# A change to a kernel

A Trainium2 kernel in Tile. Each change is traced through the code before it is run; then its result is given, and at the end why.

## The inputs

From the reference program:

~~~python
D_MODEL = 1024
BATCH = 1
SEQ = 256
DEPTH = 2
N_MIXERS = 3
N_HEADS = 8
HEAD_DIM = D_MODEL // N_HEADS
ROT_DIM = HEAD_DIM // 4
ROPE_THETA = 500000.0
MOBA_BLOCK = 256
MOBA_TOPK = 3
Q_CHUNK = 16
POOL_WINDOWS = (2, 4, 8, 16)
N_POOL_GROUPS = len(POOL_WINDOWS)
POOL_GROUP_DIM = D_MODEL // N_POOL_GROUPS
CONV_WIDTH = 3
D_FF = 4 * D_MODEL
NORM_EPS = 1e-6
NEG_INF = -1e30
DEPTH_2 = 1
N_MEM = 256
SSD_EXPAND = 2
D_INNER = SSD_EXPAND * D_MODEL
SSD_HEAD_DIM = 64
SSD_HEADS = D_INNER // SSD_HEAD_DIM
SSD_GROUPS = 4
SSD_STATE = 128
CONV_WIDTH_2 = 4
SSD_CHUNK = 128
XBC_DIM = D_INNER + 2 * SSD_GROUPS * SSD_STATE
MLA_HEADS = 16
QK_NOPE_DIM = 64
QK_ROPE_DIM = 32
QK_HEAD_DIM = QK_NOPE_DIM + QK_ROPE_DIM
V_HEAD_DIM = 64
Q_LORA_RANK = 384
KV_LORA_RANK = 256
ROPE_THETA_2 = 10000.0
Q_BLOCK = 128
XA_HEADS = 4
XA_HEAD_DIM = D_MODEL // XA_HEADS
N_EXPERT_GROUPS = 4
EXPERTS_PER_GROUP = 8
N_EXPERTS = N_EXPERT_GROUPS * EXPERTS_PER_GROUP
TOP_K = 2
D_EXPERT = 256
def setup_inputs(seed=0):
    out = dict(first_inputs(seed))
    for name, value in second_inputs(seed + 1).items():
        if name != "x":
            out[name + "_2"] = value
    return out
def setup_inputs(seed=0):
    import zlib
    import numpy as np
    out = dict(_drawn_inputs(seed))
    spreads = {}
    factors = {'conv_b_2': 2.972,
     'ssd_norm_2': 3.568,
     'q_a_norm_2': 5.51,
     'kv_a_norm_2': 8.0,
     'norm_xattn_2': 8.0,
     'norm_mem_2': 8.0,
     'norm_moe_2': 3.189,
     'b_router_group_2': 6.037,
     'b_router_expert_2': 7.08,
     'norm_final_2': 2.809}
    for name, (base, spread) in spreads.items():
        noise = np.random.default_rng([zlib.crc32(name.encode()), seed]).standard_normal(out[name].shape)
        drawn = base * np.exp(spread * noise) if base else spread * noise
        out[name] = jnp.asarray(drawn.astype(out[name].dtype))
    for name, factor in factors.items():
        out[name] = (out[name] * factor).astype(out[name].dtype)
    return out
~~~

## The kernel

This version passes the check below. Parts that the changes do not touch are left out, as marked.

~~~python
import heapq
import math
from contextlib import ExitStack
import numpy as np
import concourse.bass as bass
import concourse.bacc as bacc
import concourse.tile as tile
from concourse import mybir
from concourse.bass_utils import run_bass_kernel_spmd as _run
F32 = mybir.dt.float32
F32R = mybir.dt.float32r
BF16 = mybir.dt.bfloat16
I32 = mybir.dt.int32
AF = mybir.ActivationFunctionType
OP = mybir.AluOpType
AX = mybir.AxisListType
PSUM = bass.MemoryType.PSUM
D = 1024
NB = -float(2.0 ** 100)
EPS = 1e-6
# ... lines 21 to 112 left out
def make_consts(inp):
# ... lines 114 to 131 left out
    c.add("pri", row(np.array([4, 3, 2, 1, 8, 7, 6, 5, 4, 3, 2, 1], np.float32)))
# ... lines 133 to 135 left out
    c.add("pgrp", row(np.arange(4, dtype=np.float32)))
# ... lines 137 to 147 left out
class Any:
    def __getattr__(self, _):
# ... lines 150 to 152 left out
    def __getitem__(self, _):
# ... lines 154 to 171 left out
class Stream:
# ... lines 173 to 184 left out
    def _slot(self, used, col):
        for r in self.rings:
            if sum(1 for u in used if u is r) < r[col]:
                return r
        return None
    def _dmas(self):
        while self.di < len(self.order):
            r = self._slot([u for _, u in self.raw], 2)
            if r is None:
                return
            _, w, o = self.order[self.di]
# ... lines 196 to 199 left out
    def split(self):
        while self.live and self.live[0][0].done:
            self.live.pop(0)
        r = self._slot([u for _, u, _ in self.live], 3)
        if r is None or self.si == len(self.order):
# ... lines 205 to 207 left out
        t, _ = self.raw.pop(0)
        hi = r[0].tile([128, CH], F32R, name="whi" + r[1], bufs=r[3])
        lo = r[0].tile([128, CH], F32R, name="wlo" + r[1], bufs=r[3])
        self.nc.scalar.activation(hi[:, :w], t[:, :w], AF.Copy)
        self.nc.vector.tensor_tensor(lo[:, :w], t[:, :w], hi[:, :w].bitcast(F32), op=OP.subtract)
# ... lines 213 to 216 left out
    def trickle(self, clk):
        while self.order is not None and clk >= self.due and self.split():
            self.due = max(self.due, clk - self.slack) + self.pace
    def get(self, key, w):
        if self.order is None:
# ... lines 222 to 226 left out
        while self.si <= i:
            assert self.split()
        return next(c for c, _, k in self.live if k == i)
class Handle:
    done = False
class Sched:
# ... lines 233 to 243 left out
    def _step(self):
        due, _, gen, h = heapq.heappop(self.heap)
        self.clk = max(self.clk, due)
        try:
            self.push(self.clk + next(gen), gen, h)
# ... lines 249 to 251 left out
    def pump(self):
        while self.heap and self.heap[0][0] <= self.clk:
            self._step()
    def wait(self, *hs):
        while not all(h.done for h in hs):
            self._step()
    def main(self, *gens):
        for g in gens:
            for _ in g:
                self.pump()
                self.stream.trickle(self.clk)
class XT:
    def __init__(self, sch, hi, lo, mod=8):
        self.sch, self.hi, self.lo, self.mod, self.need, self.rms = sch, hi, lo, mod, {}, {}
    def _wait(self, k, t):
        h = self.need.get((k // 4, t))
        if h is not None and not h.done:
            self.sch.wait(h)
    def tok(self, k, t):
        self._wait(k, t)
        ts = slice(t * 128, t * 128 + 128)
        return self.hi[:, k, ts], self.lo[:, k, ts]
    def all(self, k):
        self._wait(k, 0)
        self._wait(k, 1)
        return self.hi[:, k, :], self.lo[:, k, :]
(R_MIX0, R_MLP0, R_MIX1, R_PSC, R_MLP1, R_FIN, R_MIX2, R_QKV, R_SSD0, R_SSD1, R_XA, R_MEM, R_MOE, R_FIN2) = range(14)
def build(nc, tc, dram, coff, order, dump=None):
    V, A, G, T_ = nc.vector, nc.scalar, nc.gpsimd, nc.tensor
    real = order is not None
    mark = getattr(dump, "mark", lambda n: None) if real else (lambda n: None)
    if real and hasattr(dump, "wrap"):
        T_ = dump.wrap(T_)
    es = ExitStack()
    def pool(name, stack=None):
        cm = tc.tile_pool(name=name, bufs=1, reuse_waits="tile")
        return (stack or es).enter_context(cm)
    sb = pool("sb")
    pp = es.enter_context(tc.tile_pool(name="pp", bufs=1, space=PSUM))
    es.enter_context(tc.manual_schedule())
    S = Stream(nc, sb, dram["wst"], order)
    sch = Sched(S)
    def dmp(name, ap):
        if dump is not None and real:
            dump(nc, name, ap)
    def mm(out, a, b, start, stop, n, f32=False):
        T_.matmul(out, a, b, start=start, stop=stop)
        sch.clk += (4 * max(n, 60) if f32 or n < 256 else n) / 2400.0
    def tr(out, in_):
        T_.transpose(out, in_, ident)
        sch.clk += 0.11
    def mm3(out, a, b, n, first, last):
        mm(out, a[0], b[0], first, False, n)
        mm(out, a[0], b[1], False, False, n)
        mm(out, a[1], b[0], False, last, n)
    ncst = max(o + n for o, n in coff.values())
    x = sb.tile([128, 2, D], F32, name="x")
    for t in range(2):
        nc.sync.dma_start(x[:, t, :], dram["x"][:, t, :])
    def load_row(i):
        r = sb.tile([128, D], F32, name="row", bufs=2)
        G.dma_start(r, dram["rows"][i])
        return r
    row0 = sb.tile([128, D], F32, name="row", bufs=2)
    A.dma_start(row0, dram["rows"][R_MIX0])
    cst = sb.tile([128, ncst], F32, name="cst")
    A.dma_start(cst, dram["cst"])
    posi = sb.tile([128, 4], I32, name="posi")
    A.dma_start(posi, dram["pos"])
    if real:
        S._dmas()
    def C(name, a=0, b=None):
        o, n = coff[name]
        return cst[:, o + a:o + (n if b is None else b)]
    ident = sb.tile([128, 128], F32, name="ident")
    G.memset(ident, 1.0)
    G.affine_select(ident, ident, pattern=[[-1, 128]], compare_op=OP.is_equal, fill=0.0, base=0, channel_multiplier=1)
    identb = sb.tile([128, 128], BF16, name="identb")
    def w_ps():
        return pp.tile([128, 512], F32, name="psw", bufs=4)
    def a_ps():
        return pp.tile([128, 512], F32, name="psa", bufs=4)
    def acc4():
        return [[a_ps(), a_ps()], [a_ps(), a_ps()]]
    def t2():
        return sb.tile([128, 512], F32, name="t2", bufs=6)
    def small(w=8, nm="sml", b=16):
        return sb.tile([128, w], F32, name=nm, bufs=b)
    HS = [slice(0, 512), slice(512, 1024)]
# ... lines 341 to 358 stand in the diff
            tr(p[:, i * 128:i * 128 + 128], src[:, i * 128:i * 128 + 128])
        pv = p[:, :nk * 128].rearrange("p (k t) -> p k t", k=nk)
        ts = slice(t * 128, t * 128 + 128)
        h = dst.hi[:, k0:k0 + nk, ts]
        A.activation(h, pv, AF.Copy)
        V.tensor_tensor(dst.lo[:, k0:k0 + nk, ts], pv, h.bitcast(F32), op=OP.subtract)
    def split_ps(p, hi, lo):
        A.activation(hi, p, AF.Copy)
        V.tensor_tensor(lo, p, hi.bitcast(F32), op=OP.subtract)
    def proj_tok(keys, nk, N, xt, evac, bank=None, tfirst=False):
        p = [(bank or a_ps)(), (bank or a_ps)()]
        if tfirst:
            cs_ = []
            for t in range(2):
                k = 0
                for j, (key, kp) in enumerate(keys):
                    if t == 0:
                        cs_.append(S.get(key, kp * N))
                    c = cs_[j]
                    for i in range(kp):
                        mm3(p[t][:, :N], xt.tok(k, t), c.col(i, N), N, k == 0, k == nk - 1)
                        k += 1
                        yield
                    c.done = t == 1
                evac(t, p[t][:, :N])
            return
        k = 0
        for key, kp in keys:
            c = S.get(key, kp * N)
            for t in range(2):
                for i in range(kp):
                    mm3(p[t][:, :N], xt.tok(k + i, t), c.col(i, N), N, k + i == 0, k + i == nk - 1)
                    yield
                if k + kp == nk:
                    evac(t, p[t][:, :N])
            c.done = True
            k += kp
    def proj_feat(keys, nk, xt, evac, halves=False):
        def part(o, c, ks):
            for k in ks:
                w = c.col(k, 128)
                xh, xl = xt.all(k)
                mm(o, w[0], xh, k == 0, False, 256)
                mm(o, w[1], xh, False, False, 256)
                mm(o, w[0], xl, False, k == nk - 1, 256)
                if k % 2:
                    yield
        for j in range(0, len(keys), 2):
            if halves and j == 0:
                cs_ = [S.get(keys[i], nk * 128) for i in range(2)]
                ps = [w_ps(), w_ps()]
                for ks in (range(0, nk // 2), range(nk // 2, nk)):
                    for c, p in zip(cs_, ps):
                        yield from part(p[:, 0:256], c, ks)
                for c in cs_:
                    c.done = True
                evac(j, [p[:, 0:256] for p in ps])
                continue
            p = w_ps()
            for i in range(2):
                c = S.get(keys[j + i], nk * 128)
                yield from part(p[:, i * 256:i * 256 + 256], c, range(nk))
                c.done = True
            evac(j, [p])
    def outer(keys, ks, nk, xt, acc):
        for key, k in zip(keys, ks):
            c = S.get(key, 1024)
            for t in range(2):
                for n in range(2):
                    mm3(acc[t][n], xt.tok(k % xt.mod, t), c.col(n, 512), 512, k == 0, k == nk - 1)
                    yield
            c.done = True
    def outer_tail(keys, ks, nk, xts, acc, after):
        cs_ = []
        for t in range(2):
            for n in range(2):
                for j, (k, xt) in enumerate(zip(ks, xts)):
                    if len(cs_) == j:
                        cs_.append(S.get(keys[j], 1024))
                    c = cs_[j]
# ... lines 439 to 443 left out
    use = {}
    def acquire(nm, n):
        while use.get(nm, 0) >= n:
            yield 0.4
        use[nm] = use.get(nm, 0) + 1
    def free(nm):
        use[nm] -= 1
    def causal_head(atp, q, k, v, dk, dv, b0, scale, put):
# ... lines 452 to 458 left out
        A.copy(o[:dk, :], p[:dk, :])
# ... lines 460 to 466 left out
        V.scalar_tensor_tensor(sm, p[:, :384], scale, C("mask"), OP.mult, OP.add)
        nm = small()
        V.tensor_reduce(nm[:, 0:1], sm[:, 0:128], AX.X, OP.max, negate=True)
        V.tensor_reduce(nm[:, 1:2], sm[:, 128:384], AX.X, OP.max, negate=True)
        A.activation(sm[:, 0:128], sm[:, 0:128], AF.Exp, bias=nm[:, 0:1], accum_out=nm[:, 2:3])
        A.activation(sm[:, 128:384], sm[:, 128:384], AF.Exp, bias=nm[:, 1:2], accum_out=nm[:, 3:4])
        yield 2.4
        V.reciprocal(nm[:, 4:6], nm[:, 2:4])
# ... lines 475 to 483 left out
        A.copy(o, p[:, :384])
# ... lines 485 to 490 left out
    def rope(rt, cs_, heads):
        m = sb.tile([128, 2, 4, 32], F32, name="rp", bufs=2)
        mc, ms = m[:, 0, :heads, :], m[:, 1, :heads, :]
        for i, o in ((0, mc), (1, ms)):
            c = cs_[:, i, :].unsqueeze(1).to_broadcast([128, heads, 16])
            for us in (slice(0, 16), slice(16, 32)):
                V.tensor_tensor(o[:, :, us], rt[:, :, us], c, OP.mult)
        V.tensor_tensor(rt[:, :, 0:16], mc[:, :, 0:16], ms[:, :, 16:32], OP.subtract)
        V.tensor_tensor(rt[:, :, 16:32], mc[:, :, 16:32], ms[:, :, 0:16], OP.add)
    cs = sb.tile([128, 2, 2, 2, 16], F32, name="cs")
    def rope_tables(tp_):
# ... lines 502 to 507 left out
        for t in range(2):
            for s in range(2):
                V.tensor_scalar(ang[:, t * 4 + s * 2:t * 4 + s * 2 + 2, :],
                                C("freq", s * 16, s * 16 + 16).unsqueeze(1).to_broadcast([128, 2, 16]),
# ... lines 512 to 542 left out
    def pre_norm(t, n, row, r, fin=None):
        def chain():
            xs = t2()
            V.tensor_tensor(xs, x[:, t, HS[n]], row[:, HS[n]], OP.mult)
            sq_acc(x[:, t, HS[n]], 512, r[:, t * 8 + n:t * 8 + n + 1])
            yield 1.5
            transp(xs, 4, X0, n * 4, t)
        def rchain():
            rsqrt(r[:, t * 8 + 2:t * 8 + 3], r[:, t * 8:t * 8 + 1], D, r[:, t * 8 + 1:t * 8 + 2])
# ... lines 552 to 566 left out
    def qk_ev(i, qk):
        def f(t, p):
            sch.wait(X0.rms[t])
            A.activation(qk[:, t, :], p, AF.Copy, scale=r0[:, t * 8 + 2:t * 8 + 3])
# ... lines 571 to 574 left out
    def l0_proj(i):
# ... lines 576 to 580 left out
        yield from proj_tok([(("v", i, c), 4) for c in range(2)], 8, 256, X0,
                            lambda t, p: A.activation(v[:, t, :], p, AF.Copy, scale=r0[:, t * 8 + 2:t * 8 + 3]))
        hands[i] = []
        for h in range(2):
            sl = lambda b, h=h: (lambda t: qk[:, t, b + h * 128:b + h * 128 + 128])
# ... lines 586 to 588 left out
            hands[i].append(sch.spawn(causal_head(bp, sl(0), sl(256), lambda t, h=h: v[:, t, h * 128:h * 128 + 128],
# ... lines 590 to 614 left out
    def resid(acc, t, n, scale=None):
        xs = x[:, t, HS[n]]
        if scale is None:
            V.tensor_tensor(xs, acc[t][n], xs, OP.add)
        else:
            V.scalar_tensor_tensor(xs, acc[t][n], scale, xs, OP.mult, OP.add)
# ... lines 621 to 629 left out
    def mlp(l, after):
        acc = acc4()
        hs = {}
        def ev(j, ps):
            r = t2()
# ... lines 635 to 642 left out
            V.tensor_tensor(hl.rearrange("p k t -> p (k t)"), r, hf.bitcast(F32), op=OP.subtract)
            hs[j] = XT(sch, hh, hl, 2)
        for j in range(0, 32, 2):
            yield from proj_feat([("up", l, j), ("up", l, j + 1)], 8, X0, lambda _, ps, j=j: ev(j, ps), halves=j == 0)
# ... lines 647 to 657 left out
    xn = lp.tile([128, 2, D], F32, name="xn")
    G.dma_start(xn, dram["mem"])
    band = lp.tile([128, 4 * 384 + 1024], F32, name="band")
    G.dma_start(band, dram["band"])
    r2 = small(16, "rp2", 1)
    xn_h = {}
    def full_norm(src, row, dst, r, t):
        for n in range(2):
            sq_acc(src(n), 512, r[:, n:n + 1])
        yield 1.2
        rsqrt(r[:, 2:3], r[:, 0:1], D, r[:, 1:2])
        for n in range(2):
            V.scalar_tensor_tensor(dst(n), src(n), r[:, 2:3], row[:, HS[n]], OP.mult, OP.mult)
    def mem_norm(dst, mem, row):
        def chain(t):
            r = small()
            xs = [t2(), t2()]
            yield from full_norm(lambda n: mem[:, t, HS[n]], row, lambda n: xs[n], r, t)
# ... lines 676 to 685 left out
    def after_m0(acc, t, n):
        resid(acc, t, n, r1[:, t * 8 + 3:t * 8 + 4])
        if n:
            xn_h[t] = sch.spawn(full_norm(lambda n: x[:, t, HS[n]], row_p, lambda n: xn[:, t, HS[n]],
                                          r2[:, t * 8:t * 8 + 3], t))
    row_k = lp.tile([128, D], F32, name="rowk")
    G.dma_start(row_k, dram["rows"][R_MEM])
# ... lines 693 to 695 left out
    def kproj(i):
        def ev(_, ps):
            kT = lp.tile([128, 512], F32, name="kT0", bufs=2)
            A.copy(kT, ps[0])
            G.dma_start(dram["kts"][:, i * 512:i * 512 + 512], kT)
        return proj_feat([("xk", 2 * i), ("xk", 2 * i + 1)], 8, X2, ev)
    row_s = load_row(R_PSC)
    row_m = lp.tile([128, D], F32, name="rowm")
    G.dma_start(row_m, dram["rows"][R_MLP1])
    def band_mm(t):
        for hf in range(2):
# ... lines 707 to 717 left out
            o = t2()
            iv = band[:, 1536 + hf * 512:2048 + hf * 512].rearrange("p (g t) -> p g t", g=2)[:, :, t * 128:t * 128 + 128]
            V.tensor_tensor(o.rearrange("p (g k t) -> p g k t", g=2, k=2), p.rearrange("p (g k t) -> p g k t", g=2, k=2),
                            iv.unsqueeze(2).to_broadcast([128, 2, 2, 128]), OP.mult)
# ... lines 722 to 724 left out
            A.activation(hi, ov, AF.Copy)
            V.tensor_tensor(X0.lo[:, hf * 4:hf * 4 + 4, ts], ov, hi.bitcast(F32), op=OP.subtract)
# ... lines 727 to 729 left out
    def pool_mm(t, c):
# ... lines 731 to 737 left out
        o = t2()
        V.tensor_tensor(o, p, row_s[:, HS[c]], OP.mult)
        V.tensor_tensor(x[:, t, HS[c]], x[:, t, HS[c]], o, OP.add)
# ... lines 741 to 755 left out
    def after_m1(acc, t, n):
        resid(acc, t, n, r3[:, t * 8 + 3:t * 8 + 4])
        o = t * 8
        xs = x[:, t, HS[n]]
        sq_acc(xs, 512, r4[:, o + n:o + n + 1])
        V.tensor_tensor(xs, xs, row_f[:, HS[n]], OP.mult)
        sq_acc(xs, 512, r4[:, o + 2 + n:o + 3 + n])
        if n:
            def chain():
# ... lines 765 to 767 left out
                V.tensor_scalar(c(6), c(5), EPS, D * EPS * EPS, OP.mult, OP.add)
                V.scalar_tensor_tensor(c(6), c(2), c(6), c(3), OP.add, OP.add)
                rsqrt(c(7), c(6), D, eps=0.0)
                us = []
                for m in range(2):
                    u = t2()
                    V.scalar_tensor_tensor(u, x[:, t, HS[m]], c(7), row_x[:, HS[m]], OP.mult, OP.mult)
# ... lines 775 to 778 left out
            def rchain():
                c = lambda i: r4[:, o + i:o + i + 1]
                rsqrt(c(4), c(5), D)
# ... lines 782 to 787 left out
    def m1():
        for i, _ in enumerate(mlp(1, after_m1)):
# ... lines 790 to 799 left out
    ymla = bp.tile([128, 2, D], F32, name="ymla")
# ... lines 801 to 809 left out
    def lora_norm(src, d, row, dst, t):
        def chain():
            r = small()
            sq_acc(src, d, r[:, 0:1])
            yield 1.0
            rsqrt(r[:, 1:2], r[:, 0:1], d)
            xs = t2()[:, :d]
            V.scalar_tensor_tensor(xs, src, r[:, 1:2], row, OP.mult, OP.mult)
# ... lines 818 to 820 left out
    def g1_ev(t, p):
        A.copy(g1t[:, t, :], p)
        lora_norm(g1t[:, t, 0:384], 384, row_q[:, 0:384], qaT, t)
        G.tensor_copy(kpe[:, t, :], g1t[:, t, 416:448])
        rope(kpe[:, t, :].unsqueeze(1), cs[:, t, 1], 1)
    def g2_ev(t, p):
        A.copy(ckv[:, t, :], p)
        lora_norm(ckv[:, t, :], 256, row_q[:, 384:640], kvT, t)
    def z_proj(n):
        return proj_tok([(("z", n, c), 2) for c in range(4)], 8, 512, X0,
                        lambda t, p: A.copy(zt[:, t, n * 512:n * 512 + 512], p))
    mq, mh = {}, {}
    def mla_proj(hg):
# ... lines 834 to 838 left out
        def evq(t, p):
            A.copy(q[:, t, :, :], p.rearrange("p (h e) -> p h e", e=96))
            rope(q[:, t, :, 64:96], cs[:, t, 1], 4)
        def evk(t, p):
            A.copy(k[:, t, :, 0:64], p[:, 0:256].rearrange("p (h e) -> p h e", e=64))
            A.copy(v[:, t, :], p[:, 256:512])
            G.tensor_copy(k[:, t, :, 64:96], kpe[:, t, :].unsqueeze(1).to_broadcast([128, 4, 32]))
# ... lines 846 to 859 left out
    def mixgen(*parts):
        left = []
        for g, n in parts:
            for i, _ in enumerate(g):
                yield
                if n is not None and i + 1 >= n:
# ... lines 866 to 878 left out
    def some(n):
        for _ in range(n):
            try:
                next(zg)
# ... lines 883 to 890 left out
    tri = C("tri")
# ... lines 892 to 898 left out
    for t in range(2):
        for n in range(2):
            A.copy(ymla[:, t, HS[n]], acc[t][n])
# ... lines 902 to 913 left out
    ep = pool("s1", s1_)
    def ssd_setup():
        V.tensor_copy(selr, C("selq"))
        for j in range(4):
            V.tensor_scalar(maskb[:, j, :], tri, -1.0, -NB, OP.add, OP.mult)
        u, e, s, z = [ep.tile([128, 2, 32], F32, name="sp%d" % i) for i in range(4)]
        V.tensor_tensor(u, g1t[:, :, 384:416], C("dtb").unsqueeze(1).to_broadcast([128, 2, 32]), OP.add)
        V.scalar_tensor_tensor(e, u, -1.0, u, OP.mult, OP.max)
        A.activation(e, e, AF.Exp, scale=-1.0)
        av = small(32, "av", 1)
        A.activation(av, C("alog"), AF.Exp)
        yield 1.5
        V.tensor_single_scalar(z, e, 2.0, OP.add)
        V.reciprocal(z, z)
# ... lines 928 to 936 left out
        V.scalar_tensor_tensor(adt, dt, -1.0, av.unsqueeze(1).to_broadcast([128, 2, 32]), OP.mult, OP.mult)
        ones = ep.tile([128, 128], F32, name="ones")
# ... lines 939 to 946 left out
        A.copy(acf, p[:, 0:64])
        V.tensor_single_scalar(nac, ac, -1.0, OP.mult)
        A.activation(ea1, ac[:, 1, :], AF.Exp)
        V.tensor_tensor(w0, p[:, 64:96], ac[:, 0, :], OP.subtract)
        A.activation(w0, w0, AF.Exp)
# ... lines 952 to 955 left out
        Rf = t2().rearrange("p (j t) -> p j t", j=4)
        for j in range(4):
            V.tensor_scalar(Rf[:64, j, :], p[:64, 0:128], C("m4", j, j + 1)[:64], None, OP.mult)
        V.tensor_copy(Rh[:64], Rf[:64])
        V.tensor_tensor(Rl[:64], Rf[:64], Rh[:64].bitcast(F32), op=OP.subtract)
# ... lines 961 to 965 left out
    def xbc_ev(c0):
        def chain(p):
            acs = []
            for i in range(2):
                ch = c0 + i
                pi = p[:, i * 256:i * 256 + 256]
                cw = lambda k: C("cw", ch * 4 + k, ch * 4 + k + 1)
                ac = ep.tile([128, 256], F32, name="cva", bufs=6)
                A.activation(ac, pi, AF.Identity, bias=C("cb", ch, ch + 1), scale=cw(3))
                acs.append(ac)
            for i in range(2):
                ch = c0 + i
                pi = p[:, i * 256:i * 256 + 256]
                cw = lambda k: C("cw", ch * 4 + k, ch * 4 + k + 1)
# ... lines 980 to 1010 left out
    ep = pool("s2", s2_)
# ... lines 1012 to 1015 left out
    b64 = lambda ap: ap.unsqueeze(2).to_broadcast([128, 8, 64])
    h64 = lambda ap: ap.rearrange("p (h e) -> p h e", e=64)
    def ssd_group(g):
# ... lines 1019 to 1026 left out
        bt = ep.tile([128, 384], F32, name="bt", bufs=2)
        A.copy(bt, p[:, 0:384])
        yield 2.0
        for c in range(2):
            Ms = []
            if c:
                yield from acquire("xw", 1)
                xw = ep.tile([128, 512], F32, name="xw", bufs=1)
                G.tensor_tensor(h64(xw), h64(xtk[:, 0, gs]), b64(w0[:, g8]), OP.mult)
            for q in range(2):
# ... lines 1037 to 1039 left out
                sq = selr[:64, c * 8 + hq // 4:c * 8 + hq // 4 + 1].to_broadcast([64, 128])
# ... lines 1041 to 1043 left out
                M = ep.tile([128, 512], F32, name="M", bufs=3)
                for j in range(4):
                    js = slice(j * 128, j * 128 + 128)
                    A.activation(M[:, js], p[:, js], AF.Exp, bias=nac[:, c, hq + j:hq + j + 1])
# ... lines 1048 to 1053 left out
            if c == 1:
# ... lines 1055 to 1058 left out
                st = ep.tile([128, 512], F32, name="st", bufs=1)
                A.copy(st, p)
            yield from acquire("y", 2)
            y = ep.tile([128, 512], F32, name="y", bufs=2)
            G.tensor_tensor(h64(y), h64(xtk[:, c, gs]), b64(C("dsk")[:, g8]), OP.mult)
# ... lines 1064 to 1072 left out
            if c == 1:
# ... lines 1074 to 1077 left out
                o = t2()
# ... lines 1079 to 1084 left out
            rsqrt(r[:, 1:2], r[:, 0:1], 512)
            V.scalar_tensor_tensor(y, y, r[:, 1:2], row_n[g // 2][:, HS[g % 2]], OP.mult, OP.mult)
            yield 2.5
            while g >= 2 and not so_done.get(g - 2):
# ... lines 1089 to 1091 left out
    def ssd_all():
        for g in range(4):
# ... lines 1094 to 1096 left out
            while g >= 1 and not ssd_h[g - 1].done:
# ... lines 1098 to 1100 left out
    def gate_ev(n, dst, y):
        def f(t, p):
            if y is None:
                A.activation(dst[:, t, HS[n]], p, AF.Sigmoid)
            else:
                s = t2()
                A.activation(s, p, AF.Sigmoid)
                V.tensor_tensor(y[:, t, HS[n]], y[:, t, HS[n]], s, OP.mult)
# ... lines 1109 to 1112 left out
    def so(g):
        while g not in ssd_h:
# ... lines 1115 to 1131 left out
    def merge(acc, t, n):
        def chain():
            m = t2()
            V.tensor_tensor(m, acc[t][n], sig[:, t, HS[n]], OP.mult)
            V.tensor_tensor(m, m, ymla[:, t, HS[n]], OP.add)
# ... lines 1137 to 1141 left out
    mem = ap_.tile([128, 2, D], F32, name="mem")
    G.dma_start(mem, dram["mem"])
# ... lines 1144 to 1147 left out
    G.dma_start(kT.rearrange("p k t -> p (k t)"), dram["kts"])
# ... lines 1149 to 1154 left out
    def after_mix(t, n):
        resid(acc2, t, n)
        if n:
            def chain():
                r = small()
                us = [t2(), t2()]
                yield from full_norm(lambda n: x[:, t, HS[n]], row_x, lambda n: us[n], r, t)
# ... lines 1162 to 1184 left out
    for n in range(2):
        sch.main(proj_tok([(("xv", n, c), 2) for c in range(4)], 8, 512, memT,
                          lambda t, p, n=n: A.copy(vm[:, t, HS[n]], p)))
# ... lines 1188 to 1193 left out
    def xa_head(h):
# ... lines 1195 to 1200 left out
        V.tensor_reduce(nm[:, 0:2], p.rearrange("p (t m) -> p t m", t=2), AX.X, OP.max)
        V.tensor_single_scalar(nm[:, 0:2], nm[:, 0:2], -1.0 / 16.0, OP.mult)
        sm = ap_.tile([128, 512], F32, name="xsm", bufs=2)
        for t in range(2):
            A.activation(sm[:, t * 256:t * 256 + 256], p[:, t * 256:t * 256 + 256], AF.Exp, bias=nm[:, t:t + 1],
                         scale=1.0 / 16.0, accum_out=nm[:, 2 + t:3 + t])
        V.reciprocal(nm[:, 4:6], nm[:, 2:4])
        for t in range(2):
            V.tensor_scalar(sm[:, t * 256:t * 256 + 256], sm[:, t * 256:t * 256 + 256], nm[:, 4 + t:5 + t], None, OP.mult)
        yield 4.5
        p = w_ps()
        for m in range(2):
            for t in range(2):
                tr(p[:, m * 256 + t * 128:m * 256 + t * 128 + 128], sm[:, t * 256 + m * 128:t * 256 + m * 128 + 128])
        pT = ap_.tile([128, 512], F32, name="xpT", bufs=1)
        A.copy(pT, p)
        yield 1.8
        p = w_ps()
        for c in range(2):
            for m in range(2):
                mm(p[:, c * 256:c * 256 + 256], vm[:, m, (2 * h + c) * 128:(2 * h + c) * 128 + 128],
                   pT[:, m * 256:m * 256 + 256], m == 0, m == 1, 256, True)
        split_ps(p, X2.hi[:, 2 * h:2 * h + 2, :].rearrange("p k t -> p (k t)"),
                 X2.lo[:, 2 * h:2 * h + 2, :].rearrange("p k t -> p (k t)"))
    mark("xq")
    for h in range(4):
        sch.main(xq_proj(h))
    mark("xo")
    acc3 = acc4()
    for h in range(2):
        sch.wait(b2h[h])
        sch.main(outer([("xo", 2 * h), ("xo", 2 * h + 1)], [2 * h, 2 * h + 1], 8, X2, acc3))
    sch.wait(b2h[2], b2h[3])
    row_e = load_row(R_MOE)
    th, tl_ = [r.rearrange("p (t d) -> p t d", t=2) for r in Rt[0:2]]
    tTf = zt[:, :, 0:1024].rearrange("p t (k f) -> p t k f", k=8)
    rw = g1t[:, 0, 0:288]
    G.dma_start(rw, dram["rw"])
    lg = sb.tile([128, 2, 36], F32, name="lg")
    cin = sb.tile([128, 2, 9], F32, name="cin")
    re = small(16, "rs", 2)
    lg_h = {}
    def route_pre(t, n):
        resid(acc3, t, n)
        def chain():
            xs = t2()
            V.tensor_tensor(xs, x[:, t, HS[n]], row_e[:, HS[n]], OP.mult)
            sq_acc(x[:, t, HS[n]], 512, re[:, t * 8 + n:t * 8 + n + 1])
            yield 1.5
            p = w_ps()
            for i in range(4):
                tr(p[:, i * 128:i * 128 + 128], xs[:, i * 128:i * 128 + 128])
            A.copy(tTf[:, t, n * 4:n * 4 + 4, :], p.rearrange("p (k t) -> p k t", k=4))
            if n:
                rsqrt(cin[:, t, 8:9], re[:, t * 8:t * 8 + 1], D, re[:, t * 8 + 1:t * 8 + 2])
            A.activation(th[:, t, HS[n]], xs, AF.Copy)
            V.tensor_tensor(tl_[:, t, HS[n]], xs, th[:, t, HS[n]].bitcast(F32), op=OP.subtract)
            if n:
                yield 1.0
                q = w_ps()
                for k in range(8):
                    mm(q[:, 0:36], tTf[:, t, k, :], rw[:, k * 36:k * 36 + 36], k == 0, k == 7, 36, True)
                V.scalar_tensor_tensor(lg[:, t, :], q[:, 0:36], cin[:, t, 8:9], C("rb"), OP.mult, OP.add)
        lg_h[t, n] = sch.spawn(chain())
    mark("xotail")
    S.due = 1e9
    sch.main(outer_tail([("xo", k) for k in range(4, 8)], list(range(4, 8)), 8, [X2] * 4, acc3, route_pre))
    mark("route")
    sch.wait(*lg_h.values())
    dmp("x_xa", x)
    xa.close()
    b2.close()
    me = ExitStack()
    ep = pool("me", me)
    S.extend(ep, 6, 1)
    if real:
        S._dmas()
    cnt = [0]
    def e2(w):
        cnt[0] += 1
        return ep.tile([128, 2, w], F32, name="r%d" % cnt[0])
    def bc2(ap, w):
        return ap.to_broadcast([128, 2, w])
    stri = ep.tile([128, 128], F32, name="stri")
# ... lines 1285 to 1302 stand in the diff
    mm(pos[:, 4:8], stri, og[:, 1, :], False, True, 4, True)
    mm(pos[:, 8:12], ones, og[:, 0, :], True, False, 4, True)
    mm(pos[:, 8:12], ones, og[:, 1, :], False, True, 4, True)
    off = e2(4)
    V.tensor_scalar(off, og, 1024.0, -1024.0, OP.mult, OP.add)
    eg = e2(4)
    V.tensor_tensor(eg, gl, bc2(m, 4), OP.subtract)
    A.activation(eg, eg, AF.Exp)
    sg = e2(4)
    V.tensor_tensor(sg, pos[:, 0:8].rearrange("p (t g) -> p t g", t=2), og, OP.mult)
    V.tensor_tensor(sg, sg, off, OP.add)
    sel = ep.tile([128, 2, 512], F32R, name="sel")
    for t in range(2):
        V.tensor_tensor(sel[:, t, :].rearrange("p (g j) -> p g j", g=4),
                        C("iota").unsqueeze(1).to_broadcast([128, 4, 128]),
                        sg[:, t, :].unsqueeze(2).to_broadcast([128, 4, 128]), OP.is_equal)
    mark("gather")
    xgh = [Rt[2].rearrange("p (k s) -> p k s", k=4), ep.tile([128, 4, 512], F32R, name="xgh")]
    xgl = [Rt[3].rearrange("p (k s) -> p k s", k=4), ep.tile([128, 4, 512], F32R, name="xgl")]
    def xg(k, a, w):
        return xgh[k // 4][:, k % 4, a:a + w], xgl[k // 4][:, k % 4, a:a + w]
    S.due, S.pace, S.slack = sch.clk, 1.0, 0.0
    def gather(sl, w):
        for k in range(8):
            S.trickle(sch.clk)
            ks = slice(k * 128, k * 128 + 128)
            for src, d, eng in zip((th, tl_), xg(k, 0, w), (A, V)):
                p = w_ps()
                for t in range(2):
                    mm(p[:, :w], src[:, t, ks], sl[:, t, :w], t == 0, t == 1, w)
                if eng is A:
                    A.copy(d, p[:, :w])
                else:
# ... lines 1336 to 1370 stand in the diff
    V.tensor_single_scalar(cn[:, 4:8], cn[:, 0:4], 128.5, OP.is_gt)
    V.tensor_reduce(cn[:, 0:1], cn[:, 4:8], AX.X, OP.add)
    V.tensor_tensor(cn[:, 4:8], cn[:, 4:8], C("pgrp"), OP.mult)
    V.tensor_reduce(cn[:, 1:2], cn[:, 4:8], AX.X, OP.add)
    V.tensor_copy(cni, cn[:, 0:2])
    selT = ep.tile([128, 4, 256], F32R, name="selT")
    cS = ep.tile([128, 4, 9], F32, name="cS")
    def slots(sl, g):
        p = w_ps()
        for t in range(2):
            tr(p[:, t * 128:t * 128 + 128], sl[:, t, :].bitcast(F32))
        for t in range(2):
            mm(p[:, 256:265], sl[:, t, :].bitcast(F32), cin[:, t, :], t == 0, t == 1, 9, True)
        A.copy(selT[:, g, :], p[:, 0:256])
        A.copy(cS[:, g, 8:9], p[:, 264:265])
        V.tensor_scalar(cS[:, g, 0:8], p[:, 256:264], cS[:, g, 8:9], None, OP.mult)
    def act_chain(p, comb, rms, out):
        s = ep.tile([128, 256], F32, name="es", bufs=2)
        A.activation(s, p[:, 0:256], AF.Silu, scale=rms)
        V.scalar_tensor_tensor(s, p[:, 256:512], comb, s, OP.mult, OP.mult)
        yield 2.6
        q = w_ps()
        for k in range(2):
            tr(q[:, k * 128:k * 128 + 128], s[:, k * 128:k * 128 + 128])
        ah = ep.tile([128, 2, 128], F32R, name="ah", bufs=2)
        al = ep.tile([128, 2, 128], F32R, name="al", bufs=2)
        split_ps(q[:, 0:256].rearrange("p (k t) -> p k t", k=2), ah, al)
        out.extend([ah, al])
    def gate_up(p, c, ck, xh):
        for i in range(2):
            mm3(p, xh(2 * c + i), ck.col(i, 512), 512, c + i == 0, c == 3 and i == 1)
    def down(yac, a, k, ck, first, last):
        for n in range(2):
            mm3(yac[n], (a[0][:, k, :], a[1][:, k, :]), ck.col(n, 512), 512, first and k == 0, last and k == 1)
    def scatter(yac, sT, after=None):
        sp = []
        for n in range(2):
            yh = ep.tile([128, 512], F32R, name="yh", bufs=2)
            yl = ep.tile([128, 512], F32R, name="yl", bufs=2)
            split_ps(yac[n], yh, yl)
            sp.append((yh, yl))
        yield 1.5
        for t in range(2):
            for n in range(2):
                p = w_ps()
                ts = slice(t * 128, t * 128 + 128)
                mm(p, sT[:, ts], sp[n][0], True, False, 512)
                mm(p, sT[:, ts], sp[n][1], False, True, 512)
                xs = x[:, t, HS[n]]
                V.tensor_tensor(xs, p, xs, OP.add)
                if after is not None:
                    after(t, n)
                yield 0.6
    row_o = load_row(R_FIN2)
# ... lines 1425 to 1440 stand in the diff
    def expert(e):
        g = e // 8
        if e % 8 == 0:
            st["y", g] = [a_ps(), a_ps()]
        p = w_ps()
        xh = lambda k: xg(k, g * 128, 128)
        for c in range(4):
            ck = S.get(("gu", e, c), 1024)
            gate_up(p, c, ck, xh)
            ck.done = True
            yield
            if c == 3 and e:
                finish(e - 1)
                yield
        a = []
        if e < 4:
            slots(sel[:, :, e * 128:e * 128 + 128], e)
        st["a", e] = (a, sch.spawn(act_chain(p, cS[:, g, e % 8:e % 8 + 1], cS[:, g, 8:9], a)))
    def finish(e):
        g = e // 8
        a, h = st.pop(("a", e))
        sch.wait(h)
        cks = []
        first, last = e % 8 == 0, e % 8 == 7
        for n, k in ([(0, 0), (0, 1), (1, 0), (1, 1)] if last else [(0, 0), (1, 0), (0, 1), (1, 1)]):
            if len(cks) == k:
                cks.append(S.get(("ed", e, k), 1024))
            mm3(st["y", g][n], (a[0][:, k, :], a[1][:, k, :]), cks[k].col(n, 512), 512, first and k == 0, last and k == 1)
            cks[k].done = n == 1
        if last:
            st["s", g] = sch.spawn(scatter(st.pop(("y", g)), selT[:, g, :], after_moe if g == 3 else None),
                                   0.0 if g == 3 else 2.0)
    for e in range(32):
# ... lines 1474 to 1479 stand in the diff
    rg = nc.values_load(cni[0:1, 1:2], min_val=0, max_val=3)
    with tc.If(rc > 0):
        sel2 = sel[:, :, 0:128]
        slot = e2(1)
        V.tensor_reduce(slot, sg, AX.X, OP.max)
        for t in range(2):
            V.tensor_single_scalar(slot[:, t, :], slot[:, t, :], -128.0, OP.add)
            V.tensor_scalar(sel2[:, t, :], C("iota"), slot[:, t, :], None, OP.is_equal)
        gather(sel2, 128)
        slots(sel2, 0)
        yac = [a_ps(), a_ps()]
        def dyn(off):
            raw = sb.tile([128, CH], F32, name="raw", bufs=RB)
            hi = sb.tile([128, CH], F32R, name="whi", bufs=HB)
            lo = sb.tile([128, CH], F32R, name="wlo", bufs=HB)
            nc.sync.dma_start(raw, dram["wex"][bass.ds(rg, 1), off].rearrange("a p n -> p (a n)") if real else 0)
            A.activation(hi, raw, AF.Copy)
            V.tensor_tensor(lo, raw, hi.bitcast(F32), op=OP.subtract)
            return Chunk(hi, lo)
        for e in range(8):
            p = w_ps()
            for c in range(4):
                gate_up(p, c, dyn(e * 6 + c), lambda k: xg(k, 0, 128))
            a = []
            for _ in act_chain(p, cS[:, 0, e:e + 1], cS[:, 0, 8:9], a):
                pass
            for k in range(2):
# ... lines 1507 to 1512 stand in the diff
    return S
def prepare(inputs):
    c, cst = make_consts(inputs)
    rec = build(Any(), Any(), {k: Any() for k in ("wst", "cst", "x", "pos", "band", "rows", "mem", "wex", "out", "kts", "rw")},
                c.off, None).rec
    h = Host(inputs)
    g = h.g
    moe = [("gu", e, i) if i < 4 else ("ed", e, i - 4) for e in range(32) for i in range(6)]
    lay = [(k, w) for k, w in rec if k[0] not in ("gu", "ed")] + [(k, 1024) for k in moe]
    offs, parts, o = {}, [], 0
    for key, w in lay:
        a = np.ascontiguousarray(h.chunk(key))
        assert a.shape == (128, w), (key, a.shape, w)
        parts.append(a.reshape(-1))
        offs[key] = o
        o += a.size
    order = [(k, w, offs[k]) for k, w in rec]
    assert sorted(offs) == sorted(k for k, _ in rec)
    exo = offs["gu", 0, 0]
    wst = np.concatenate(parts)
    tm = lambda a: np.ascontiguousarray(np.asarray(a).reshape(2, 128, -1).transpose(1, 0, 2))
    pos = np.stack([np.asarray(g["positions"])[0].reshape(2, 128), np.asarray(g["positions_2"])[0].reshape(2, 128)], axis=1)
    pos = np.ascontiguousarray(pos.reshape(4, 128).T).astype(np.int32)
    vecs = [g["norm_mix"][0], g["norm_mlp"][0], g["norm_mix"][1], g["pool_scale"][0], g["norm_mlp"][1], g["norm_final"],
            g["norm_mix_2"][0], np.concatenate([g["q_a_norm_2"][0], g["kv_a_norm_2"][0], np.zeros(384, np.float32)]),
            g["ssd_norm_2"][0, :1024], g["ssd_norm_2"][0, 1024:], g["norm_xattn_2"][0], g["norm_mem_2"][0],
            g["norm_moe_2"][0], g["norm_final_2"]]
    rows = np.stack([np.broadcast_to(np.asarray(v).reshape(1, D), (128, D)) for v in vecs])
    arrays = {"wst": wst, "cst": cst, "x": tm(g["x"]), "pos": pos, "band": make_band(),
              "rows": np.ascontiguousarray(rows), "mem": tm(g["mem_2"]),
              "rw": np.ascontiguousarray(_blk(h.router, 0, 8, 0, 36))}
    return c, order, exo, arrays
def kernel(**inputs):
    c, order, exo, arrays = prepare(inputs)
    nc = bacc.Bacc("TRN2", target_bir_lowering=False, num_devices=1)
    dram = {}
    for k, a in arrays.items():
        dram[k] = nc.dram_tensor(k + "_d", a.shape, mybir.dt.from_np(a.dtype), kind="ExternalInput").ap()
    dram["wex"] = dram["wst"][exo:].rearrange("(g n p c) -> g n p c", g=4, n=48, p=128)
    dram["kts"] = nc.dram_tensor("kts_d", (128, 2048), F32, kind="Internal").ap()
    dram["out"] = nc.dram_tensor("out_d", (256, D), F32, kind="ExternalOutput").ap()
    with tile.TileContext(nc) as tc:
        build(nc, tc, dram, c.off, order)
    r = _run(nc, [{k + "_d": a for k, a in arrays.items()}], core_ids=[0])
    return r.results[0]["out_d"].reshape(1, 256, D)
~~~

## The check

Each version is built for the chip and then run in the instruction-level simulator with its race detector on. The run must end, and the outputs must be finite and agree with the reference within bounds. A version can fail by a data race, a semaphore race, a deadlock, NaN or inf, wrong values, a read of memory that it has not written, or a refusal by the build. The simulator fills memory that was never written with NaN and refuses most reads of bytes that still belong to an earlier tile. Tile gives a tile its slot at its first write; tiles of one tag take their slots in the order in which the code first writes them, while other ready work may be reordered; a deadlock over slots is found when the kernel is built.

## Change 1, to the kernel above

~~~diff
--- before.py
+++ after.py
@@ -341,18 +341,26 @@
     def sq_acc(src, d, out):
         jk = sb.tile([128, 512], BF16, name="jk", bufs=1)
         A.activation(jk[:, :d], src, AF.Square, accum_out=out)
-    def rsqrt(y, ss, d, ss2=None, eps=EPS):
+    def rsqrt_ops(y, ss, d, ss2=None, eps=EPS):
         w = small()
         v, vh, h = w[:, 0:1], w[:, 1:2], w[:, 2:3]
         if ss2 is not None:
             V.tensor_tensor(v, ss, ss2, OP.add)
             ss = v
+            yield
         V.tensor_scalar(v, ss, 1.0 / d, eps, OP.mult, OP.add)
+        yield
         V.tensor_single_scalar(vh, v, -0.5, OP.mult)
         V.tensor_scalar(y.bitcast(I32), v.bitcast(I32), -0.5, float(0x5F3759DF), OP.mult, OP.add)
+        yield
         for _ in range(3):
             V.tensor_scalar(h, y, y, vh, OP.mult, OP.mult)
+            yield
             V.tensor_scalar(y, h, 1.5, y, OP.add, OP.mult)
+            yield
+    def rsqrt(*a, **k):
+        for _ in rsqrt_ops(*a, **k):
+            pass
     def transp(src, nk, dst, k0, t):
         p = w_ps()
         for i in range(nk):
@@ -1285,18 +1293,27 @@
     G.tensor_tensor(stri, C("tri"), ident, OP.subtract)
     ones = ep.tile([128, 128], F32, name="ones2")
     G.memset(ones, 1.0)
-    def first_hot(src, mx, w, po):
+    def fold(E, o, src, w, op):
+        if E is V:
+            V.tensor_reduce(o, src, AX.X, op)
+            return
+        while w > 1:
+            w //= 2
+            d = o if w == 1 else e2(w)
+            G.tensor_tensor(d, src[:, :, 0:w], src[:, :, w:2 * w], op)
+            src = d
+    def first_hot(E, src, mx, w, po):
         o = e2(w)
-        V.tensor_tensor(o, src, bc2(mx, w), OP.is_equal)
-        V.tensor_tensor(o, o, C("pri", po, po + w).unsqueeze(1).to_broadcast([128, 2, w]), OP.mult)
+        E.tensor_tensor(o, src, bc2(mx, w), OP.is_equal)
+        E.tensor_tensor(o, o, C("pri", po, po + w).unsqueeze(1).to_broadcast([128, 2, w]), OP.mult)
         b = e2(1)
-        V.tensor_reduce(b, o, AX.X, OP.max)
-        V.tensor_tensor(o, o, bc2(b, w), OP.is_equal)
+        fold(E, b, o, w, OP.max)
+        E.tensor_tensor(o, o, bc2(b, w), OP.is_equal)
         return o
     gl = lg[:, :, 0:4]
     m = e2(1)
     V.tensor_reduce(m, gl, AX.X, OP.max)
-    og = first_hot(gl, m, 4, 0)
+    og = first_hot(V, gl, m, 4, 0)
     pos = w_ps()
     mm(pos[:, 0:4], stri, og[:, 0, :], True, True, 4, True)
     mm(pos[:, 4:8], ones, og[:, 0, :], True, False, 4, True)
@@ -1336,35 +1353,36 @@
                     V.tensor_copy(d, p[:, :w])
     gather(sel, 512)
     gw = e2(1)
-    V.tensor_reduce(gw, eg, AX.X, OP.add)
+    fold(G, gw, eg, 4, OP.add)
     V.reciprocal(gw, gw)
     ein = e2(8)
     em = ep.tile([128, 2, 4, 8], F32, name="em")
-    V.tensor_tensor(em, lg[:, :, 4:36].rearrange("p t (g e) -> p t g e", g=4), og.unsqueeze(3).to_broadcast([128, 2, 4, 8]),
+    G.tensor_tensor(em, lg[:, :, 4:36].rearrange("p t (g e) -> p t g e", g=4), og.unsqueeze(3).to_broadcast([128, 2, 4, 8]),
                     OP.mult)
-    V.tensor_reduce(ein, em.rearrange("p t g e -> p t e g"), AX.X, OP.add)
+    G.tensor_tensor(em[:, :, 0:2, :], em[:, :, 0:2, :], em[:, :, 2:4, :], OP.add)
+    G.tensor_tensor(ein, em[:, :, 0, :], em[:, :, 1, :], OP.add)
     m1_ = e2(1)
-    V.tensor_reduce(m1_, ein, AX.X, OP.max)
-    o1 = first_hot(ein, m1_, 8, 4)
+    fold(G, m1_, ein, 8, OP.max)
+    o1 = first_hot(G, ein, m1_, 8, 4)
     ex = e2(8)
-    V.scalar_tensor_tensor(ex, o1, -3.0e38, ein, OP.mult, OP.add)
+    G.scalar_tensor_tensor(ex, o1, -3.0e38, ein, OP.mult, OP.add)
     m2_ = e2(1)
-    V.tensor_reduce(m2_, ex, AX.X, OP.max)
-    o2 = first_hot(ex, m2_, 8, 4)
+    fold(G, m2_, ex, 8, OP.max)
+    o2 = first_hot(G, ex, m2_, 8, 4)
     dd = e2(1)
-    V.tensor_tensor(dd, m2_, m1_, OP.subtract)
+    G.tensor_tensor(dd, m2_, m1_, OP.subtract)
     A.activation(dd, dd, AF.Exp)
     s1 = e2(1)
-    V.tensor_single_scalar(s1, dd, 1.0, OP.add)
+    G.tensor_single_scalar(s1, dd, 1.0, OP.add)
     V.reciprocal(s1, s1)
-    V.tensor_tensor(s1, s1, gw, OP.mult)
+    G.tensor_tensor(s1, s1, gw, OP.mult)
     s2 = e2(1)
-    V.tensor_tensor(s2, s1, dd, OP.mult)
+    G.tensor_tensor(s2, s1, dd, OP.mult)
     c8 = e2(8)
     ct = e2(8)
-    V.tensor_tensor(c8, o1, bc2(s1, 8), OP.mult)
-    V.tensor_tensor(ct, o2, bc2(s2, 8), OP.mult)
-    V.tensor_tensor(cin[:, :, 0:8], c8, ct, OP.add)
+    G.tensor_tensor(c8, o1, bc2(s1, 8), OP.mult)
+    G.tensor_tensor(ct, o2, bc2(s2, 8), OP.mult)
+    G.tensor_tensor(cin[:, :, 0:8], c8, ct, OP.add)
     cn = ep.tile([128, 8], F32, name="cn")
     cni = ep.tile([128, 2], I32, name="cni")
     V.tensor_copy(cn[:, 0:4], pos[:, 8:12])
@@ -1425,16 +1443,18 @@
     fo = {}
     rf = small(16, "rs", 2)
     def after_moe(t, n):
-        o = fo[n] = t2()
+        o = fo[t, n] = t2()
         sq_acc(x[:, t, HS[n]], 512, rf[:, t * 8 + n:t * 8 + n + 1])
         G.tensor_tensor(o, x[:, t, HS[n]], row_o[:, HS[n]], OP.mult)
-        if n:
-            r = rf[:, t * 8 + 2:t * 8 + 3]
-            rsqrt(r, rf[:, t * 8:t * 8 + 1], D, rf[:, t * 8 + 1:t * 8 + 2])
-            A.activation(fo[0], fo[0], AF.Copy, scale=r)
-            V.tensor_scalar(o, o, r, None, OP.mult)
-            for m in range(2):
-                nc.sync.dma_start(dram["out"][t * 128:t * 128 + 128, HS[m]], fo[m])
+    def final():
+        rs_ = [rf[:, t * 8 + 2:t * 8 + 3] for t in range(2)]
+        for _ in zip(*(rsqrt_ops(rs_[t], rf[:, t * 8:t * 8 + 1], D, rf[:, t * 8 + 1:t * 8 + 2]) for t in range(2))):
+            pass
+        for t in range(2):
+            A.activation(fo[t, 0], fo[t, 0], AF.Copy, scale=rs_[t])
+            V.tensor_scalar(fo[t, 1], fo[t, 1], rs_[t], None, OP.mult)
+            for n in range(2):
+                nc.sync.dma_start(dram["out"][t * 128:t * 128 + 128, HS[n]], fo[t, n])
     mark("experts")
     S.pace = 0.0
     st = {}
@@ -1474,6 +1494,7 @@
         sch.main(expert(e))
     finish(31)
     sch.wait(*(st["s", g] for g in range(4)))
+    final()
     dmp("x_moe", x)
     mark("if")
     rc = nc.values_load(cni[0:1, 0:1], min_val=0, max_val=1)
@@ -1507,6 +1528,7 @@
                 down(yac, a, k, dyn(e * 6 + 4 + k), e == 0, e == 7)
         for _ in scatter(yac, selT[:, 0, :], after_moe):
             pass
+        final()
     me.close()
     mix.close()
     es.close()
~~~

### Trace

1. The hunks, in order.
- H1: `rsqrt` becomes the generator `rsqrt_ops` plus a wrapper that drains it. It touches tag `sml` (`bufs=16`), columns 0 to 2 of `w`.
- H2: adds `fold(E, o, src, w, op)`, with new `e2` tiles in `ep` on the GpSimd branch. `first_hot` takes an engine; `og` is made with `V`.
- H3: moves the expert routing from `V` to `G`: `gw`, `em` [128,2,4,8], `ein`, `m1_`, `o1`, `ex`, `m2_`, `o2`, `dd`, `s1`, `s2`, `c8`, `ct`, `cin[:, :, 0:8]`. All are SBUF fp32.
- H4: `fo` is keyed by `(t, n)`; the normalisation and the DMAs to `dram["out"]` move to `final()`. It touches tags `t2` (`bufs=6`), `sml`, `rs`.
- H5: `final()` after `sch.wait(...)` on the four scatters.
- H6: `final()` inside `tc.If(rc > 0)` after the second scatter.

2. H1. Does the wrapper emit the old sequence? `for _ in rsqrt_ops(*a, **k): pass` runs to exhaustion, so the add, the two `v`/`vh` ops, the seed and three Newton pairs come out in the same order. Existing callers are unchanged.

3. H4, the `zip`. Does it drop trailing instructions? With `ss2` given, each generator yields 1 + 1 + 1 + 6 = 9 times. The last statement is `V.tensor_scalar(y, h, 1.5, y, ...)` followed by `yield`. Round 9 emits that instruction for t=0 and then for t=1. Round 10 stops on generator 0 with nothing left in either one. Each generator calls `small()` once, so two of 16 `sml` slots are added, with separate `v`, `vh`, `h`. The outputs are `rf` columns 2 and 10; the inputs are columns 0,1 and 8,9, all written by `sq_acc` in `after_moe`. Every instruction is issued.

4. H4, slots of `t2`. Before, two `fo` tiles lived at once; now `fo[0,0]`, `fo[0,1]`, `fo[1,0]`, `fo[1,1]` live until their DMAs in `final()`. That is 4 of 6. Do other `t2` tiles compete? In the printed expert code `act_chain` uses `es`, `ah`, `al`, `scatter` uses `yh`, `yl`, and `slots` uses none. Only the scatter of g=3 calls `after_moe`. Inside the `If`, four more are taken; the first four have their last readers, the `dma_start` calls, issued before the block. Two free slots plus those released cover them, so no slot cycle forms.

5. H4/H5, values. `fo[t, n]` holds `x * row_o`; `final` scales `fo[t,0]` on `A` and `fo[t,1]` on `V` by `rs_[t]`, as the old code did, and writes rows `t*128..t*128+128`, columns `HS[n]`. `after(t, n)` is called right after the add into `x[:, t, HS[n]]` in the last group's scatter, as before. All four `fo` keys exist when `sch.wait` returns, because scatter g=3 is among the handles. In H6 the dictionary has been overwritten with the four new tiles before `final()` reads it. The second set of writes to `out` is a traced write-after-write on a DRAM tensor, now issued later within the block.

6. H2, `fold` by hand. For `fold(G, gw, eg, 4, add)`: w=2, `d = src[0:2] + src[2:4]`; w=1, `o = d[0:1] + d[1:2]`, the sum of four. For w=8 with max: w=4 takes [0:4] against [4:8], w=2 takes [0:2] against [2:4], w=1 takes [0:1] against [1:2]. Each `d` is a fresh `e2` tile with its own name, written before it is read. `fold` rebinds `w` locally, so `bc2(b, w)` in `first_hot` keeps 8. The added tiles amount to a few hundred bytes per partition. On the `V` branch the call is the old `tensor_reduce`.

7. H3, `ein`. The old line summed over g. The new pair gives `em[g0]+em[g2]` and `em[g1]+em[g3]` in place, then adds the two. `og` is one-hot, so three terms are zero and the order changes nothing. The in-place write covers `0:2`, which is exactly its first input and disjoint from `2:4`.

8. H3, memory legality. The Trainium skill, page "PSUM — Partial Sum Buffer", states that GpSimd can neither read nor write PSUM. Do any moved instructions touch it? `lg`, `og`, `eg`, `cin` and the `e2` tiles are SBUF. The two readers of `pos`, `V.tensor_tensor(sg, pos[:, 0:8]...)` and `V.tensor_copy(cn[:, 0:4], pos[:, 8:12])`, stay on `V`. No PSUM operand reaches `G`.

9. H3, ordering. The Trainium skill, page "GPSIMD Engine Reference", warns that consecutive Pool instructions are no barrier between cores, for reads of partitions another core wrote. Every instruction in the chain is elementwise over the same 128 partitions, so each core reads what it wrote. The crossings are `A` to `G` (`eg`, `dd`), `G` to `V` (`gw`, `s1`), `V` to `G`, and `G` to TensorE (`cin` in `slots`). All are on pool tiles, where Tile places the waits. `cin[:, t, 8:9]` is written by `V` in `route_pre`, on other columns. Neighbours on `G` are `stri`, `ones` and `load_row(R_FIN2)`, which depend on nothing later in the chain.

10. H3, instruction legality. Which forms are new on `G`? The printed passing code runs `tensor_tensor` with `mult` and `subtract`, `tensor_copy`, `memset`, `affine_select` and DMAs there. The change adds five forms:
- `tensor_tensor` with `add`, on fp32
- `tensor_tensor` with `max`, in `fold`
- `tensor_tensor` with `is_equal`, four times in `first_hot`
- `G.scalar_tensor_tensor(ex, o1, -3.0e38, ein, ...)`
- `G.tensor_single_scalar`

The fp32 add is measured on GpSimd in the page cited in step 9, which closes that form. For the others the Trainium skill does not say that GpSimd accepts them. It describes the engine's opcodes as software kernels found through a dispatch table, so a form that runs on VectorE does not carry over by itself. Elsewhere in the kernel every `scalar_tensor_tensor`, every `is_equal` between tensors and every max sits on `V`. No printed line closes this suspicion. The first such instruction is `fold(G, m1_, ein, 8, OP.max)`.

11. Weighing. Steps 2 to 9 close on printed lines: the arithmetic is preserved, the slots suffice at 4 of 6, and the crossings are tracked. Step 10 stays open, with four forms that neither the code nor the Trainium skill supports on GpSimd. One refusal among them suffices. It would come at build time, on every schedule, ahead of any run-time fault. This is a likelihood, not a proof; if all four are accepted, the version should pass, the riskiest access being `fo[t, n]`, closed by `bufs=6`. The forecast is a refusal by the build of an operation moved to GpSimd, most probably the max or `is_equal` `tensor_tensor`, or the `scalar_tensor_tensor`.

Verdict before the run: the build refuses it (chance of passing: 30 in 100).

### Result

The version was refused by the build.

~~~text
AssertionError: tensor_tensor on nc.gpsimd: max with in0 dt.float32, in1 dt.float32 and out dt.float32 has no Pool-engine datapath: with a floating-point out the Pool engine runs only pow, or add, subtract and mult on floating-point inputs (neuron-cc: NCC_IBIR766 "the Pool engine only supports pow/add/subtract/mult for float TensorTensor", or NCC_IXCG966 / NCC_IXCG083 when in0 is a 32- or 64-bit integer); use nc.vector.tensor_tensor
  line 1577, in kernel: build(nc, tc, dram, c.off, order)
  line 1365, in build: fold(G, m1_, ein, 8, OP.max)
  line 1303, in fold: G.tensor_tensor(d, src[:, :, 0:w], src[:, :, w:2 * w], op)
~~~

## Trying a fix

Step 10 found this: the message names its first suspect, `fold(G, m1_, ein, 8, OP.max)`, line 1365. Float `max` in `tensor_tensor` has no Pool datapath; of the float `tensor_tensor` ops only pow, add, subtract and mult do. Both maxima and `is_equal` must return to `V`, as should the unproven `G.scalar_tensor_tensor` between them.

~~~diff
--- before.py
+++ after.py
@@ -1305,9 +1305,9 @@
     def first_hot(E, src, mx, w, po):
         o = e2(w)
-        E.tensor_tensor(o, src, bc2(mx, w), OP.is_equal)
+        V.tensor_tensor(o, src, bc2(mx, w), OP.is_equal)
         E.tensor_tensor(o, o, C("pri", po, po + w).unsqueeze(1).to_broadcast([128, 2, w]), OP.mult)
         b = e2(1)
-        fold(E, b, o, w, OP.max)
-        E.tensor_tensor(o, o, bc2(b, w), OP.is_equal)
+        fold(V, b, o, w, OP.max)
+        V.tensor_tensor(o, o, bc2(b, w), OP.is_equal)
         return o
     gl = lg[:, :, 0:4]
@@ -1363,10 +1363,10 @@
     G.tensor_tensor(ein, em[:, :, 0, :], em[:, :, 1, :], OP.add)
     m1_ = e2(1)
-    fold(G, m1_, ein, 8, OP.max)
+    fold(V, m1_, ein, 8, OP.max)
     o1 = first_hot(G, ein, m1_, 8, 4)
     ex = e2(8)
-    G.scalar_tensor_tensor(ex, o1, -3.0e38, ein, OP.mult, OP.add)
+    V.scalar_tensor_tensor(ex, o1, -3.0e38, ein, OP.mult, OP.add)
     m2_ = e2(1)
-    fold(G, m2_, ex, 8, OP.max)
+    fold(V, m2_, ex, 8, OP.max)
     o2 = first_hot(G, ex, m2_, 8, 4)
     dd = e2(1)
~~~

Every `tensor_tensor` left on `G` in the routing is an add, subtract or mult of fp32, which the message allows. The restored `V` forms ran in the passing kernel. New crossings between `V` and `G` inside `first_hot` are on pool tiles, so Tile adds the waits, and no slots are added. The remaining risk is `G.tensor_single_scalar(s1, dd, 1.0, OP.add)`, which the first refusal could hide; a float add makes acceptance likely. Chance of passing: 84 in 100.

The patched version passed the check.

The run confirms that the build accepts the adds, subtract and mults left on `G`, and `G.tensor_single_scalar`; the patched version was not run on a chip. "Both maxima" undercounts: `fold(E, b, o, w, OP.max)` is a third max fold, also patched. The patch cures the fault for the check and gives up the `G` placement of max, `is_equal` and `scalar_tensor_tensor`. No run tested the last move alone, so its need is not proven.

## Why change 1 failed

The message supplies the deciding rule: with a floating-point output, the Pool engine's `tensor_tensor` runs only pow, or add, subtract and mult on floating-point inputs. The op that a helper passes on counts as much as one written in the call. Before the change, every max of the routing was a `V.tensor_reduce`, and `first_hot` issued its `is_equal` on `V`, so the rule did not apply to them.

On a chip. The build refuses this version, so no program exists and nothing reaches a chip.

The trace in hindsight. The forecast was right. Step 10 decided it: it listed the forms new on `G` and named the first unsupported call. Two steps are incomplete. Step 9's list of crossings leaves out `G` to `A` on `dd`, which is a pool tile like the others. Step 10 passes over the engine-selection table of the page cited in step 9, which advises against elementwise max on GpSimd only on grounds of speed; the message shows that the fp32 `tensor_tensor` form is refused outright. Step 10 rested on a likelihood, not a stated rule; the message supplies the rule, settles max, and by its wording excludes `is_equal` too. The patched version passed with `G.tensor_single_scalar` in place, which settles that form for the check. `G.scalar_tensor_tensor` stays unsettled, because the patched version has it on `V`. Step 3 says that two `sml` slots are added, which is false as a count: the old `after_moe` also called `rsqrt`, and so `small()`, once per `t`, and only the lifetimes of the two tiles now overlap. Step 4 counted `t2` users from printed code only; the patched version keeps the four `fo` tiles and `final()`, which settles that doubt for the check.

To carry over. When fp32 `tensor_tensor` work is moved from VectorE to GpSimd, check the ALU op of each call, including ops passed through a helper such as `fold`. With a floating-point output the build accepts only pow, add, subtract and mult there, so max and `is_equal` fall outside.
